# Rebalancing weight-residual work between the Pool and Vector engines, with reordered tensor, scalar and vector steps in the first block's attention and convolution phase and new weight-split positions in the second block's scan

A Trainium2 kernel in raw Bass, reviewed for correctness before it was run.

## The reference

~~~python
import jax, jax.numpy as jnp
from jax import lax
import numpy as np
import math
D_MODEL = 1024
BATCH = 1
SEQ = 512
DEPTH = 1
ATTN_HEADS = 8
HEAD_DIM = 64
ATTN_WIDTH = ATTN_HEADS * HEAD_DIM
CONV_WIDTH = D_MODEL - ATTN_WIDTH
CONV_KERNEL = 31
D_FF = 2816
FFN_KERNEL = 3
BLOCK_Q = 128
IN_WIDTH = 3 * ATTN_WIDTH + 2 * CONV_WIDTH
EPS = 1e-6
def rms_norm(x, g):
    xf = x.astype(jnp.float32)
    y = xf * lax.rsqrt(jnp.mean(xf * xf, axis=-1, keepdims=True) + EPS)
    return (y * g.astype(jnp.float32)).astype(x.dtype)
def layer_norm(x, g, b):
    xf = x.astype(jnp.float32)
    mu = jnp.mean(xf, axis=-1, keepdims=True)
    xc = xf - mu
    var = jnp.mean(xc * xc, axis=-1, keepdims=True)
    y = xc * lax.rsqrt(var + EPS) * g.astype(jnp.float32) + b.astype(jnp.float32)
    return y.astype(x.dtype)
def causal_depthwise_conv(x, w, b):
    k_width, channels = w.shape
    y = lax.conv_general_dilated(
        x, w[:, None, :].astype(x.dtype),
        window_strides=(1,), padding=[(k_width - 1, 0)],
        dimension_numbers=("NWC", "WIO", "NWC"),
        feature_group_count=channels)
    return y + b.astype(x.dtype)
def stick_breaking_attention(q, k, v):
    seq = q.shape[1]
    scale = q.shape[-1] ** -0.5
    outs = []
    for start in range(0, seq, BLOCK_Q):
        end = min(start + BLOCK_Q, seq)
        qb = q[:, start:end].astype(jnp.float32)
        kb = k[:, :end].astype(jnp.float32)
        vb = v[:, :end].astype(jnp.float32)
        z = jnp.einsum("bqhd,bkhd->bhqk", qb, kb) * scale
        t_idx = start + jnp.arange(end - start)[:, None]
        s_idx = jnp.arange(end)[None, :]
        mask = s_idx < t_idx
        log_beta = jax.nn.log_sigmoid(z)
        log_one_minus = jnp.where(mask, jax.nn.log_sigmoid(-z), 0.0)
        tail = lax.cumsum(log_one_minus, axis=3, reverse=True) - log_one_minus
        weights = jnp.where(mask, jnp.exp(log_beta + tail), 0.0)
        outs.append(jnp.einsum("bhqk,bkhd->bqhd", weights, vb))
    return jnp.concatenate(outs, axis=1).astype(v.dtype)
def first_inputs(seed: int = 0) -> dict:
    key = jax.random.key(seed)
    ks = jax.random.split(key, 16)
    f32 = jnp.float32
    out_scale = (2.0 * DEPTH) ** -0.5
    def nrm(k, shape, s):
        return jax.random.normal(k, shape, f32) * s
    return {
        "x": jax.random.normal(ks[0], (BATCH, SEQ, D_MODEL), f32),
        "norm1_g": 1.0 + nrm(ks[1], (DEPTH, D_MODEL), 0.02),
        "w_in": nrm(ks[2], (DEPTH, D_MODEL, IN_WIDTH), D_MODEL ** -0.5),
        "q_norm_g": 1.0 + nrm(ks[3], (DEPTH, HEAD_DIM), 0.02),
        "k_norm_g": 1.0 + nrm(ks[4], (DEPTH, HEAD_DIM), 0.02),
        "conv_dw_w": nrm(ks[5], (DEPTH, CONV_KERNEL, CONV_WIDTH), CONV_KERNEL ** -0.5),
        "conv_dw_b": nrm(ks[6], (DEPTH, CONV_WIDTH), 0.01),
        "conv_ln_g": 1.0 + nrm(ks[7], (DEPTH, CONV_WIDTH), 0.02),
        "conv_ln_b": nrm(ks[8], (DEPTH, CONV_WIDTH), 0.01),
        "w_out": nrm(ks[9], (DEPTH, D_MODEL, D_MODEL), D_MODEL ** -0.5 * out_scale),
        "norm2_g": 1.0 + nrm(ks[10], (DEPTH, D_MODEL), 0.02),
        "w_up": nrm(ks[11], (DEPTH, D_MODEL, 2 * D_FF), D_MODEL ** -0.5),
        "ffn_dw_w": nrm(ks[12], (DEPTH, FFN_KERNEL, D_FF), FFN_KERNEL ** -0.5),
        "ffn_dw_b": nrm(ks[13], (DEPTH, D_FF), 0.01),
        "w_down": nrm(ks[14], (DEPTH, D_FF, D_MODEL), D_FF ** -0.5 * out_scale),
    }
def first_block(x, norm1_g, w_in, q_norm_g, k_norm_g, conv_dw_w, conv_dw_b,
              conv_ln_g, conv_ln_b, w_out, norm2_g, w_up, ffn_dw_w, ffn_dw_b,
              w_down):
    bsz, seq, _ = x.shape
    splits = [ATTN_WIDTH, 2 * ATTN_WIDTH, 3 * ATTN_WIDTH, 3 * ATTN_WIDTH + CONV_WIDTH]
    for layer in range(DEPTH):
        h = rms_norm(x, norm1_g[layer])
        proj = h @ w_in[layer]
        q, k, v, glu_a, glu_b = jnp.split(proj, splits, axis=-1)
        q = rms_norm(q.reshape(bsz, seq, ATTN_HEADS, HEAD_DIM), q_norm_g[layer])
        k = rms_norm(k.reshape(bsz, seq, ATTN_HEADS, HEAD_DIM), k_norm_g[layer])
        v = v.reshape(bsz, seq, ATTN_HEADS, HEAD_DIM)
        attn = stick_breaking_attention(q, k, v).reshape(bsz, seq, ATTN_WIDTH)
        c = glu_a * jax.nn.sigmoid(glu_b)
        c = causal_depthwise_conv(c, conv_dw_w[layer], conv_dw_b[layer])
        c = jax.nn.silu(layer_norm(c, conv_ln_g[layer], conv_ln_b[layer]))
        mixed = jnp.concatenate([attn, c], axis=-1) @ w_out[layer]
        x = x + mixed
        h = rms_norm(x, norm2_g[layer])
        gate, val = jnp.split(h @ w_up[layer], 2, axis=-1)
        gate = jax.nn.silu(causal_depthwise_conv(gate, ffn_dw_w[layer], ffn_dw_b[layer]))
        x = x + (gate * val) @ w_down[layer]
    return x
MIX_WIDTH = D_MODEL
HG_HEADS = 4
HG_DK = 128
HG_DV = 128
HG_KEY_WIDTH = HG_HEADS * HG_DK
HG_VAL_WIDTH = HG_HEADS * HG_DV
HG_CHUNK = 64
ATT_HEADS = 8
ATT_KV_HEADS = 2
ATT_GROUP = ATT_HEADS // ATT_KV_HEADS
ATT_HD = 64
ATT_Q_WIDTH = ATT_HEADS * ATT_HD
ATT_KV_WIDTH = ATT_KV_HEADS * ATT_HD
WINDOW = 128
ATT_BLOCK = 128
HG_COLS = 2 * HG_KEY_WIDTH + 2 * HG_VAL_WIDTH
ATT_COLS = ATT_Q_WIDTH + 2 * ATT_KV_WIDTH
IN_COLS = HG_COLS + ATT_COLS
CONV_W = 3
def rmsnorm(x, w, eps=EPS):
    xf = x.astype(jnp.float32)
    inv = lax.rsqrt(jnp.mean(xf * xf, axis=-1, keepdims=True) + eps)
    return (xf * inv * w.astype(jnp.float32)).astype(x.dtype)
def hgrn2_chunkwise(q, k, v, log_f):
    B, S, H, DK = q.shape
    DV = v.shape[-1]
    n = S // HG_CHUNK
    def to_chunks(a):
        return a.astype(jnp.float32).reshape(B, n, HG_CHUNK, H, a.shape[-1]).transpose(1, 0, 3, 2, 4)
    qc, kc, vc, gc = to_chunks(q), to_chunks(k), to_chunks(v), to_chunks(log_f)
    causal = jnp.tril(jnp.ones((HG_CHUNK, HG_CHUNK), dtype=bool))[:, :, None]
    def step(state, inp):
        qi, ki, vi, gi = inp
        b = jnp.cumsum(gi, axis=2)
        rel = b[:, :, :, None, :] - b[:, :, None, :, :]
        decay = jnp.exp(jnp.where(causal, rel, -jnp.inf))
        scores = jnp.einsum('bhtk,bhsk,bhtsk->bhts', qi, ki, decay)
        intra = jnp.einsum('bhts,bhsv->bhtv', scores, vi)
        inter = jnp.einsum('bhtk,bhkv->bhtv', qi * jnp.exp(b), state)
        b_last = b[:, :, -1:, :]
        new_state = state * jnp.exp(b_last)[:, :, 0, :, None] + jnp.einsum(
            'bhsk,bhsv->bhkv', ki * jnp.exp(b_last - b), vi)
        return new_state, intra + inter
    state0 = jnp.zeros((B, H, DK, DV), jnp.float32)
    _, out = lax.scan(step, state0, (qc, kc, vc, gc))
    return out.transpose(1, 0, 3, 2, 4).reshape(B, S, H, DV)
def sliding_window_attention_with_sinks(q, k, v, sinks):
    B, S = q.shape[0], q.shape[1]
    nb = S // ATT_BLOCK
    scale = 1.0 / math.sqrt(ATT_HD)
    qb = q.astype(jnp.float32).reshape(B, nb, ATT_BLOCK, ATT_KV_HEADS, ATT_GROUP, ATT_HD)
    def band_keys(a):
        ap = jnp.pad(a.astype(jnp.float32), ((0, 0), (ATT_BLOCK, 0), (0, 0), (0, 0)))
        ap = ap.reshape(B, nb + 1, ATT_BLOCK, ATT_KV_HEADS, ATT_HD)
        return jnp.concatenate([ap[:, :-1], ap[:, 1:]], axis=2)
    kb, vb = band_keys(k), band_keys(v)
    scores = jnp.einsum('bnqhgd,bnkhd->bnhgqk', qb, kb) * scale
    qi = jnp.arange(ATT_BLOCK)[:, None]
    kj = jnp.arange(2 * ATT_BLOCK)[None, :]
    dist = qi + ATT_BLOCK - kj
    band = (dist >= 0) & (dist < WINDOW)
    key_pos = jnp.arange(nb)[:, None] * ATT_BLOCK + jnp.arange(2 * ATT_BLOCK)[None, :] - ATT_BLOCK
    mask = band[None] & (key_pos >= 0)[:, None, :]
    scores = jnp.where(mask[None, :, None, None], scores, -jnp.inf)
    sink = sinks.astype(jnp.float32).reshape(ATT_KV_HEADS, ATT_GROUP)[None, None, :, :, None, None]
    m = jnp.maximum(jnp.max(scores, axis=-1, keepdims=True), sink)
    p = jnp.exp(scores - m)
    denom = jnp.sum(p, axis=-1, keepdims=True) + jnp.exp(sink - m)
    out = jnp.einsum('bnhgqk,bnkhd->bnqhgd', p / denom, vb)
    return out.reshape(B, S, ATT_HEADS * ATT_HD)
def causal_depthwise_conv_2(a, w, b):
    C = a.shape[-1]
    y = lax.conv_general_dilated(
        a, w[:, None, :].astype(a.dtype), window_strides=(1,), padding=[(CONV_W - 1, 0)],
        dimension_numbers=('NWC', 'WIO', 'NWC'), feature_group_count=C)
    return y + b.astype(a.dtype)
def second_inputs(seed: int = 0) -> dict:
    key = jax.random.key(seed)
    ks = jax.random.split(key, 16)
    f32 = jnp.float32
    nrm = lambda k, shape, s: jax.random.normal(k, shape, f32) * s
    return {
        "x": jax.random.normal(ks[0], (BATCH, SEQ, D_MODEL), f32),
        "norm_mix_w": 1.0 + nrm(ks[1], (DEPTH, D_MODEL), 0.02),
        "w_in": nrm(ks[2], (DEPTH, D_MODEL, IN_COLS), D_MODEL ** -0.5),
        "b_attn": nrm(ks[3], (DEPTH, ATT_COLS), 0.02),
        "lb_logits": nrm(ks[4], (DEPTH + 1, HG_KEY_WIDTH), 0.1),
        "hg_norm_w": 1.0 + nrm(ks[5], (DEPTH, HG_DV), 0.02),
        "sinks": nrm(ks[6], (DEPTH, ATT_HEADS), 0.5),
        "w_out": nrm(ks[7], (DEPTH, MIX_WIDTH, D_MODEL), MIX_WIDTH ** -0.5),
        "norm_ffn_w": 1.0 + nrm(ks[8], (DEPTH, D_MODEL), 0.02),
        "w_gate": nrm(ks[9], (DEPTH, D_MODEL, D_FF), D_MODEL ** -0.5),
        "w_up": nrm(ks[10], (DEPTH, D_MODEL, D_FF), D_MODEL ** -0.5),
        "conv_w": nrm(ks[11], (DEPTH, CONV_W, D_FF), CONV_W ** -0.5),
        "conv_b": nrm(ks[12], (DEPTH, D_FF), 0.02),
        "w_down": nrm(ks[13], (DEPTH, D_FF, D_MODEL), D_FF ** -0.5),
        "final_norm_w": 1.0 + nrm(ks[14], (D_MODEL,), 0.02),
    }
def second_block(x, norm_mix_w, w_in, b_attn, lb_logits, hg_norm_w, sinks, w_out,
              norm_ffn_w, w_gate, w_up, conv_w, conv_b, w_down, final_norm_w):
    B, S, _ = x.shape
    lb_all = jnp.cumsum(jax.nn.softmax(lb_logits.astype(jnp.float32), axis=0), axis=0)[:DEPTH]
    h = x
    for l in range(DEPTH):
        u = rmsnorm(h, norm_mix_w[l])
        proj = u @ w_in[l]
        hq, hf, hi, hg, att = jnp.split(
            proj, [HG_KEY_WIDTH, 2 * HG_KEY_WIDTH, 2 * HG_KEY_WIDTH + HG_VAL_WIDTH, HG_COLS], axis=-1)
        lb = lb_all[l]
        f = lb + (1.0 - lb) * jax.nn.sigmoid(hf.astype(jnp.float32))
        log_f = jnp.log(f).reshape(B, S, HG_HEADS, HG_DK)
        k_hg = (1.0 - f).reshape(B, S, HG_HEADS, HG_DK)
        q_hg = hq.astype(jnp.float32).reshape(B, S, HG_HEADS, HG_DK) * (HG_DK ** -0.5)
        v_hg = hi.reshape(B, S, HG_HEADS, HG_DV)
        o_hg = hgrn2_chunkwise(q_hg, k_hg, v_hg, log_f)
        o_hg = rmsnorm(o_hg, hg_norm_w[l]).reshape(B, S, HG_VAL_WIDTH)
        o_hg = (o_hg * jax.nn.silu(hg.astype(jnp.float32))).astype(h.dtype)
        att = att + b_attn[l]
        aq, ak, av = jnp.split(att, [ATT_Q_WIDTH, ATT_Q_WIDTH + ATT_KV_WIDTH], axis=-1)
        o_att = sliding_window_attention_with_sinks(
            aq.reshape(B, S, ATT_HEADS, ATT_HD),
            ak.reshape(B, S, ATT_KV_HEADS, ATT_HD),
            av.reshape(B, S, ATT_KV_HEADS, ATT_HD),
            sinks[l]).astype(h.dtype)
        mix = jnp.concatenate([o_hg, o_att], axis=-1)
        h = h + mix @ w_out[l]
        v = rmsnorm(h, norm_ffn_w[l])
        gate = causal_depthwise_conv_2(v @ w_gate[l], conv_w[l], conv_b[l])
        h = h + (jax.nn.silu(gate) * (v @ w_up[l])) @ w_down[l]
    return rmsnorm(h, final_norm_w)
def setup_inputs(seed=0):
    out = dict(first_inputs(seed))
    for name, value in second_inputs(seed + 1).items():
        if name != "x":
            out[name + "_2"] = value
    return out
def reference(
    x, norm1_g, w_in, q_norm_g, k_norm_g, conv_dw_w, conv_dw_b, conv_ln_g, conv_ln_b, w_out,
    norm2_g, w_up, ffn_dw_w, ffn_dw_b, w_down, norm_mix_w_2, w_in_2, b_attn_2, lb_logits_2,
    hg_norm_w_2, sinks_2, w_out_2, norm_ffn_w_2, w_gate_2, w_up_2, conv_w_2, conv_b_2, w_down_2,
    final_norm_w_2,
):
    x = first_block(
        x, norm1_g, w_in, q_norm_g, k_norm_g, conv_dw_w, conv_dw_b, conv_ln_g, conv_ln_b, w_out,
        norm2_g, w_up, ffn_dw_w, ffn_dw_b, w_down,
    )
    return second_block(
        x, norm_mix_w_2, w_in_2, b_attn_2, lb_logits_2, hg_norm_w_2, sinks_2, w_out_2,
        norm_ffn_w_2, w_gate_2, w_up_2, conv_w_2, conv_b_2, w_down_2, final_norm_w_2,
    )
_drawn_inputs = setup_inputs
def setup_inputs(seed=0):
    import zlib
    import numpy as np
    out = dict(_drawn_inputs(seed))
    spreads = {}
    factors = {'norm1_g': 3.983,
     'q_norm_g': 8.0,
     'k_norm_g': 8.0,
     'conv_dw_b': 4.268,
     'conv_ln_g': 5.813,
     'conv_ln_b': 8.0,
     'norm2_g': 4.181,
     'ffn_dw_b': 8.0,
     'norm_mix_w_2': 3.323,
     'b_attn_2': 47.008,
     'hg_norm_w_2': 18.988,
     'sinks_2': 64.0,
     'norm_ffn_w_2': 12.406,
     'conv_b_2': 17.893,
     'final_norm_w_2': 22.957}
    for name, (base, spread) in spreads.items():
        noise = np.random.default_rng([zlib.crc32(name.encode()), seed]).standard_normal(out[name].shape)
        drawn = base * np.exp(spread * noise) if base else spread * noise
        out[name] = __import__('jax').numpy.asarray(drawn.astype(out[name].dtype))
    for name, factor in factors.items():
        out[name] = (out[name] * factor).astype(out[name].dtype)
    return out
~~~

## The kernel before

This version passed the check below.

Parts that the change does not touch are left out, as marked.

~~~python
from contextlib import ExitStack
import concourse.bass as bass
from concourse import mybir
ALU = mybir.AluOpType
ACT = mybir.ActivationFunctionType
F32 = mybir.dt.float32
F32R = mybir.dt.float32r
I32 = mybir.dt.int32
AX = mybir.AxisListType
P = 128
SEQ = 512
TT = SEQ // P
DM = 1024
KD = DM // P
DFF = 2816
KF = DFF // P
NUP = KF // 2
EPS = 1e-6
CK = 31
CT = 4
PAD = CK - 1
NEG = -1e30
U_IN, U_OUT, U_UP, U_DOWN = 0, 20, 28, 72
TURN_BANK = (6, 7, 4, 5)
U_IN2, U_OUT2, U_UP2, U_DOWN2, U_END = 94, 116, 124, 168, 190
C_N1, C_N2, C_NM, C_NF = 0, 8, 16, 24
C_CB, C_LG, C_LB, C_LL, C_HG = 32, 36, 40, 44, 52
C_FB, C_FB2, C_QG, C_KG, C_BA = 53, 75, 97, 98, 99
PROWS = (105, 66, 66, 124)
NPROW = 18
OUT_BANK = (0, 1, 2, 3, 6, 7, 2, 3)
AH = 8
Q_TILE, K_TILE = (4, 5, 0, 1), (6, 7, 2, 3)
QK_TILE = {8: 4, 9: 5, 10: 6, 11: 7, 12: 0, 13: 1, 14: 2, 15: 3}
SCALED = (4, 6, 5, 7, 0, 2, 1, 3)
SCALE_BANK = (0, 1, 2, 3, 7, 6, 7, 6)
VALUE_BANK = (7, 6, 7, 6)
GC = 27
FILL = (1, 3, 5, 7, 12, 17, 22, 27)
FILL_K = (4, 4) * 4 + (2, 2, 1, 2, 1) * 4
STATS = (0, 1, 4, 11, 14)
GATE_LEAD = (7, 9, 11, 13)
OWN_REST = {9: U_IN2 + 18, 12: U_IN2 + 19, 16: U_IN2 + 20, 20: U_IN2 + 21,
            22: U_OUT2, 24: U_OUT2 + 1, 28: U_OUT2 + 2, 32: U_OUT2 + 3}
ZOFF = (0, 640, 1024, 512)
ZLEN = (512, 384, 256, 128)
ZW = 1280
def hybrid_blocks_kernel(
    nc, x, norm1_g, w_in, q_norm_g, k_norm_g, conv_dw_w, conv_dw_b, conv_ln_g, conv_ln_b, w_out,
    norm2_g, w_up, ffn_dw_w, ffn_dw_b, w_down, norm_mix_w_2, w_in_2, b_attn_2, lb_logits_2,
    hg_norm_w_2, sinks_2, w_out_2, norm_ffn_w_2, w_gate_2, w_up_2, conv_w_2, conv_b_2, w_down_2,
    final_norm_w_2, out,
):
    with ExitStack() as ctx:
        def sb(name, shape, dt=F32, stack=ctx):
            return stack.enter_context(nc.sbuf_tensor(name, shape, dt))
        def sem(name):
            return ctx.enter_context(nc.semaphore(name))
        xT = sb("xT", [P, KD, SEQ])
        h_hi = sb("h_hi", [P, KD, SEQ], F32R)
        h_lo = sb("h_lo", [P, KD, SEQ], F32R)
        w_raw = sb("w_raw", [P, 2, 2 * DM])
        w_hi = sb("w_hi", [P, 4, DM], F32R)
        w_lo = sb("w_lo", [P, 4, DM], F32R)
        ident = sb("ident", [P, P])
        ones = sb("ones", [P, P])
        par = sb("par", [P, 4, P])
        small = sb("small", [P, 64])
        stat, rstd, ss0, mhalf = (small[:, 4 * n:4 * n + 4] for n in range(4))
        sinkb, gq8 = small[:, 16:24], small[:, 24:25]
        ssf = small[:, 32:40]
        sq = sb("sq", [P, 2, SEQ])
        diag = sb("diag", [P, TT, P])
        htmp = sb("htmp", [P, 2, SEQ])
# ... lines 75 to 131 left out
        ps = ctx.enter_context(nc.psum_tensor("ps", [P, 8, SEQ], F32))
        s_raw = [sem(f"s_raw{n}") for n in range(2)]
        s_hi = sem("s_hi")
        s_lo = sem("s_lo")
        s_used = sem("s_used")
        s_const = sem("s_const")
# ... lines 138 to 164 left out
        s_hlo = sem("s_hlo")
        s_take = sem("s_take")
        s_glu = sem("s_glu")
        s_tap = sem("s_tap")
        s_qsq = sem("s_qsq")
        s_qst = sem("s_qst")
# ... lines 171 to 281 left out
        def is_down(u):
            return U_DOWN <= u < U_IN2 or U_DOWN2 <= u < U_END
        block = ctx.enter_context(nc.Block())
        @block.sync
        def _(sp):
            def pair(p, src, at=None, first=False):
                slot = p % 2 if at is None else at
                if not first:
                    sp.wait_ge(s_lo, 2 * p - 2)
                sp.dma_start(w_raw[:, slot, :].rearrange("p (k n) -> p k n", n=src.shape[-1]),
                             src).then_inc(s_raw[slot], 16)
# ... lines 293 to 330 left out
            for n, c0 in enumerate((2560, 2048, 2304, 512, 768, 0, 256, 1024, 1280, 1536, 1792)):
                pair(U_IN2 // 2 + n, cols(w_in_2, c0))
            for n in range(4):
                pair(U_OUT2 // 2 + n, cols(w_out_2, 256 * n))
            up(w_gate_2, w_up_2, 0, U_UP2)
            sp.dma_start(gfin, final_norm_w_2.rearrange("(l n) -> l n", l=1).to_broadcast([P, DM])).then_inc(s_gf, 16)
# ... lines 337 to 349 left out
        def _(pool):
# ... lines 351 to 361 left out
            pool.memset(l32[:], 1.0 / 32).then_inc(s_const, 1)
            pool.wait_ge(s_const, 10)
            pool.affine_select(out=sel[:], in_=sel[:], compare_op=ALU.is_ge, fill=0.0, base=0,
                               pattern=[[0, 4], [-64, 32]], channel_multiplier=1).then_inc(s_const, 1)
            pool.affine_select(out=nmask[:], in_=nmask[:], compare_op=ALU.is_gt, fill=NEG, base=0,
                               pattern=[[1, P]], channel_multiplier=-1).then_inc(s_const, 1)
            pool.affine_select(out=ntri_f[:], in_=ntri_f[:], compare_op=ALU.is_ge, fill=0.0, base=0,
                               pattern=[[-1, P]], channel_multiplier=1).then_inc(s_const, 1)
            pool.wait_ge(s_const, 13)
            pool.affine_select(out=sel[:], in_=sel[:], compare_op=ALU.is_ge, fill=0.0, base=63,
                               pattern=[[0, 4], [64, 32]], channel_multiplier=-1).then_inc(s_const, 1)
            for t in range(TT):
                pool.wait_ge(s_v0, t + 1)
                pool.tensor_tensor(rstd[:, t:t + 1], stat[:, t:t + 1], mhalf[:, t:t + 1], ALU.pow).then_inc(s_r0, 1)
            def rest(at, i=0):
                pool.wait_ge(s_hi, at + 4 * i + 1)
                down = is_down(at)
                pool.tensor_tensor(unit_view(w_lo, at, down), unit_raw(at, down),
                                   unit_view(w_hi, at, down).bitcast(F32), ALU.subtract).then_inc(s_lo, 1)
            def rests(u0, n):
                if n >= 8:
                    with pool.Fori(0, n // 4) as i:
                        for c in range(4):
                            rest(u0 + c, i)
                    u0, n = u0 + 4 * (n // 4), n % 4
                for c in range(n):
                    rest(u0 + c)
            def inverse_root(n):
                pool.wait_ge(s_var, n)
                pool.tensor_tensor(rstd[:], stat[:], mhalf[:], ALU.pow).then_inc(s_rstd, 1)
            pool.wait_ge(s_lo, 2)
            rests(U_IN + 2, 2)
            rests(U_IN + 4, 16)
            rests(U_OUT, 4)
            inverse_root(1)
            def add_squares(n, m):
                pool.wait_ge(s_sq, 8 * (n - 1) + m + 1)
                if m > 1:
                    pool.wait_ge(s_acc, 5 * (n - 1) + m - 1)
                pool.tensor_tensor(htmp[:, 0, :], htmp[:, 0, :], sq[:, m % 2, :], ALU.add).then_inc(s_acc, 1)
            def projected(n, u0):
                for m in range(KD - 1):
                    rests(u0 + m, 1)
                    if 1 <= m <= 5:
                        add_squares(n, m)
            projected(1, U_OUT + 4)
            inverse_root(2)
            rests(U_UP + 3, 1)
            rests(U_UP + 4, 40)
            rests(U_DOWN, 22)
            rests(U_IN2, 2)
            for m in range(1, 6):
                add_squares(2, m)
            inverse_root(3)
            pool.wait_ge(s_diag, 3)
            rests(U_IN2 + 2, 2)
            pool.wait_ge(s_used, U_IN2)
            steps = [s_gc, 0]
            def link(ins):
                steps[1] += 1
                ins.then_inc(s_gc, 1)
                pool.wait_ge(s_gc, steps[1])
            link(pool.memset(lmask[:], 0))
            for lv in range(7):
                m = 1 << lv
# ... lines 427 to 440 left out
            assert steps[1] == GC
            rests(U_IN2 + 4, 14)
            def times_queries(i):
                j, m = i // 8, 1 << (i % 8 - 1)
# ... lines 445 to 452 left out
            inverse_root(7)
            projected(3, U_OUT2 + 4)
            inverse_root(8)
            rests(U_UP2 + 3, 1)
            rests(U_UP2 + 4, 40)
            rests(U_DOWN2, 22)
            for t in range(TT):
                pool.wait_ge(s_var, 9 + t)
# ... lines 461 to 465 left out
        def _(act):
# ... lines 467 to 503 left out
            for i in range(2):
                for c in range(4):
                    u = 4 * i + c
                    act.wait_ge(s_used, u + 1)
                    if c < 2:
                        act.activation(cy[:, 2 * i + c, :], ps[:, c, :], ACT.Sigmoid).then_inc(s_take, 1)
                    else:
                        act.activation(glu[:, 2 * i + c - 2, PAD:PAD + SEQ], ps[:, c, :], ACT.Copy).then_inc(s_take, 1)
                    lead(u + 4)
            def take_qk(u, bank):
                act.wait_ge(s_used, u + 1)
                act.activation(qk[:, QK_TILE[u], :], ps[:, bank, :], ACT.Copy).then_inc(s_take, 1)
            def square_qk(u, n):
                act.wait_ge(s_take, n)
                act.activation(sqk(u % 4), qk[:, QK_TILE[u], :], ACT.Square).then_inc(s_qsq, 1)
            def scale_root(g):
# ... lines 520 to 522 left out
                act.activation(nvar[:, 1, :], nvar[:, 1, :], ACT.Exp, scale=-0.5).then_inc(s_qr, 1)
            def value(t):
                if t < TT - 1:
                    act.wait_ge(s_vt, t + 1)
                else:
                    act.wait_ge(s_used, 20)
                act.activation(vtok[:, t, :], ps[:, VALUE_BANK[t], :], ACT.Copy).then_inc(s_vc, 1)
            def front(h):
                z = zslot(h)
                act.wait_ge(s_z, h + 1)
                if h >= 6:
                    act.wait_ge(s_pv, 1)
                act.activation(z, zps(h), ACT.Abs).then_inc(s_ab, 1)
                act.wait_ge(s_ab, 2 * h + 1)
                act.activation(z, z, ACT.Exp, scale=-1.0).then_inc(s_ab, 1)
                act.wait_ge(s_ab, 2 * h + 2)
                act.activation(z, z, ACT.Ln, bias=1.0).then_inc(s_l, 1)
            def weights(h):
                act.wait_ge(s_tail, h + 1)
                act.activation(zslot(h), zps(h), ACT.Exp).then_inc(s_w, 1)
            def attended_hi(p):
                act.wait_ge(s_pv, p + 1)
                act.activation(h_hi[:, p, :], ps[:, 7, :], ACT.Copy).then_inc(s_mhi, 1)
            for u in range(8, 12):
                take_qk(u, u % 4)
                if u < 11:
                    lead(u + 4)
                square_qk(u, u + 1)
            lead(15)
            table(6)
            scale_root(0)
            take_qk(12, 6)
            lead(16)
            act.wait_ge(s_qst, 1)
            square_qk(12, 13)
            take_qk(13, 7)
            lead(17)
            square_qk(13, 14)
            front(0)
            front(1)
            take_qk(14, 6)
            lead(18)
            square_qk(14, 15)
            weights(0)
            take_qk(15, 7)
            square_qk(15, 16)
            lead(19)
            weights(1)
            scale_root(1)
            front(2)
            front(3)
            value(0)
            value(1)
            weights(2)
            weights(3)
            front(4)
            front(5)
            value(2)
            value(3)
            lead(20)
            lead(21)
            weights(4)
            lead(22)
            lead(23)
            weights(5)
            attended_hi(0)
            front(6)
            attended_hi(1)
            front(7)
# ... lines 592 to 685 left out
            def take(n, out_ap, in_ap, func=ACT.Copy, **kw):
                act.wait_ge(s_used, U_IN2 + n + 1)
                act.activation(out_ap, in_ap, func, **kw).then_inc(s_take2, 1)
            lead(U_IN2 + 4)
            act.wait_ge(s_kv, 2)
            take(0, kT[:, 0, :], ps[:, 0, :], ACT.Identity, bias=bias(4))
# ... lines 692 to 694 left out
            for half in range(2):
                act.dma_start(kT[64 * half:64 * half + 64, 1, :],
                              kT[64 - 64 * half:128 - 64 * half, 0, :]).then_inc(s_ks, 16)
            lead(U_IN2 + 5)
            def queries(c):
                take(2 + c, aq[:, c, :], ps[:, (c + 2) % 4, :], ACT.Identity, bias=bias(c))
                lead(U_IN2 + 6 + c)
            queries(0)
            queries(1)
# ... lines 704 to 724 left out
            for n in range(8):
# ... lines 726 to 729 left out
                if n == 7:
                    lead(U_IN2 + 10 + n)
                if n < 4:
                    take(6 + n, kk[:, n, :], ps[:, n, :])
                else:
                    take(6 + n, qq[:, n - 4, :], ps[:, n - 4, :], scale=float(P) ** -0.5)
                if n < 7:
                    lead(U_IN2 + 10 + n)
                for half in range(1 if n < 2 else 0, 2):
                    act.wait_ge(s_tr, n + 1)
# ... lines 740 to 762 left out
                    if j >= 2:
                        act.wait_ge(s_yn, j - 1)
                    act.activation(htmp[:, j % 2, :], ps[:, 6, :], ACT.Copy).then_inc(s_oc, 1)
                    act.wait_ge(s_oc, 2 * j + 1)
                    act.activation(sq[:, j % 2, :], htmp[:, j % 2, :], ACT.Square).then_inc(s_oc, 1)
            def copy_between(j):
                act.wait_ge(s_ofp, j + 1)
                if j >= 2:
                    act.wait_ge(s_pvh, j - 1)
                act.activation(off[:, j % 2, 0:4, :].rearrange("p c n -> p (c n)"), ps[:, 6, :], ACT.Copy).then_inc(s_ofc, 1)
                act.activation(off[:, j % 2, 4:6, :].rearrange("p c n -> p (c n)"), ps[:, 7, 0:2 * P], ACT.Copy).then_inc(s_ofc, 1)
            for i in range(32):
                j, lv = i // 8, i % 8
                if lv == 0 and j:
                    copy_between(j - 1)
                if lv == 0:
                    between(j)
                if lv:
                    act.wait_ge(s_dif, 7 * j + lv)
                    act.activation(ee[:, i % 3, :], ee[:, i % 3, :], ACT.Exp).then_inc(s_e, 1)
                if j:
                    after(i - 8)
                if i in FILL:
                    t = FILL.index(i)
                    if t < 3:
                        act.wait_ge(s_vh, t + 1)
                        act.activation(vh[:, t, :], ps[:, t, :], ACT.Copy).then_inc(s_take2, 1)
                    elif t == 3:
                        act.wait_ge(s_used, U_IN2 + 18)
                        act.activation(vh[:, t, :], ps[:, t, :], ACT.Copy).then_inc(s_take2, 1)
                    else:
                        take(14 + t, aq[:, t - 4, :], ps[:, t - 4, :])
                        lead(U_OUT2 + t - 4)
                if i in GATE_LEAD:
                    lead(U_IN2 + 18 + GATE_LEAD.index(i))
            copy_between(3)
            act.wait_ge(s_take2, 22)
            for j in range(4):
                act.activation(aq[:, j, :], aq[:, j, :], ACT.Silu).then_inc(s_gsil, 1)
            after(26)
            for j in range(4):
                act.wait_ge(s_g2, j + 1)
                act.activation(h_hi[:, j, :], kk[:, j, :], ACT.Copy).then_inc(s_g2hi, 1)
            projected(3, U_OUT2 + 4, C_NF)
            ffn(1, U_UP2, 2, C_FB2)
            down(4, U_DOWN2, False)
            def token_squares(t, half):
                act.wait_ge(s_x, 24 + 2 * t + half + 1)
                if t:
                    act.wait_ge(s_ssf, 2 * t + half - 1)
                act.activation(chunks(cv[:, half, :]), tok(t, half), ACT.Square, scale=1.0 / 32.0,
                               accum_out=ssf[:, 2 * t + half:2 * t + half + 1]).then_inc(s_ssf, 1)
            def token_scaled(t):
                act.wait_ge(s_rstd, 9 + t)
                act.activation(chunks(obuf[:, 2 * t + 1, :]), tok(t, 1), ACT.Copy, scale=rstd[:, t:t + 1]).then_inc(s_rs, 1)
            for t in range(TT):
                token_squares(t, 0)
                if t:
                    token_scaled(t - 1)
                token_squares(t, 1)
            act.wait_ge(s_rstd, 12)
            act.wait_ge(s_yg, 2)
            act.activation(obuf[:, 7, :], obuf[:, 7, :], ACT.Copy, scale=rstd[:, 3:4]).then_inc(s_fin3, 1)
        @block.vector
        def _(dve):
            counts = {}
            def link(ins, s, base=0):
# ... lines 830 to 857 left out
            token_scale(3)
            def rest(at):
                dve.wait_ge(s_hi, at + 1)
                dve.tensor_tensor(unit_view(w_lo, at, False), unit_raw(at, False),
                                  unit_view(w_hi, at, False).bitcast(F32), ALU.subtract).then_inc(s_lo, 1)
            for k in range(KD):
                if k < 2:
                    rest(k)
                dve.wait_ge(s_hhi, k + 1)
                dve.scalar_tensor_tensor(h_lo[:, k, :], ps[:, 4 + k % 4, :], par[:, 0, C_N1 + k:C_N1 + k + 1],
# ... lines 868 to 887 left out
            def normalize(n, rb_n, gcol, bank):
                def rest(k):
                    dve.wait_ge(s_hhi, KD * n + k + 1)
                    dve.tensor_tensor(h_lo[:, k, :], htmp[:, k % 2, :], h_hi[:, k, :].bitcast(F32),
                                      ALU.subtract).then_inc(s_hlo, 1)
                dve.wait_ge(s_rb, rb_n)
                for k in range(KD):
# ... lines 895 to 898 left out
                    if k >= 1:
                        rest(k - 1)
                rest(KD - 1)
            def gain_lo(n, gcol, ks):
                for k in ks:
# ... lines 904 to 907 left out
            def gate(i):
                dve.wait_ge(s_take, 4 * i + 4)
                for c in range(2):
                    j = 2 * i + c
# ... lines 912 to 914 left out
            def tap(i, n, c):
                j = 2 * i + c
                total = ps[:, 6 + c, :] if i == 0 else cy[:, j, :]
                if n == 0:
                    dve.tensor_scalar(total, glu[:, j, 0:SEQ], par[:, 3, j:j + 1],
                                      par[:, 0, C_CB + j:C_CB + j + 1], ALU.mult, ALU.add).then_inc(s_tap, 1)
                    return
                dve.wait_ge(s_tap, 2 * CK * i + 2 * n + c - 1)
                dve.scalar_tensor_tensor(cy[:, j, :] if n == PAD else total, glu[:, j, n:n + SEQ],
                                         par[:, 3, 4 * n + j:4 * n + j + 1], total,
                                         ALU.mult, ALU.add).then_inc(s_tap, 1)
            def taps(i, n0, n1):
                for n in range(n0, n1):
                    for c in range(2):
# ... lines 929 to 936 left out
                link(dve.tensor_scalar(nvar[:, 2, :], nvar[:, 2, :], -0.5, 1.5, ALU.mult, ALU.add), s_qv)
                link(dve.tensor_tensor(nvar[:, 1, :], nvar[:, 1, :], nvar[:, 2, :], ALU.mult), s_qv)
            def scale_qk(n):
                j = SCALED[n]
                w = gq8[:, 0:1] if j in Q_TILE else par[:, 0, C_KG:C_KG + 1]
                dve.wait_ge(s_qb, n + 1)
                dve.scalar_tensor_tensor(qk[:, j, :], qk[:, j, :], w, ps[:, SCALE_BANK[n], :],
                                         ALU.mult, ALU.mult).then_inc(s_qn, 1)
            def head(h):
                z = zslot(h)
                dve.wait_ge(s_l, h + 1)
                link(dve.scalar_tensor_tensor(z, zps(h), 0.0, z, ALU.max, ALU.add), s_sp)
                if h >= 2:
                    dve.wait_ge(s_tail, h - 1)
                link(dve.tensor_copy(sp_hi[:, h % 2, :], z), s_sp)
                dve.tensor_tensor(sp_lo[:, h % 2, :], z, sp_hi[:, h % 2, :].bitcast(F32),
                                  ALU.subtract).then_inc(s_spl, 1)
            def attended_lo(p):
                dve.wait_ge(s_mhi, p + 1)
                dve.tensor_tensor(h_lo[:, p, :], ps[:, 7, :], h_hi[:, p, :].bitcast(F32),
                                  ALU.subtract).then_inc(s_mlo, 1)
            gate(0)
            taps(0, 0, CK)
            gate(1)
            taps(1, 0, 2)
            scale_variance(0)
            taps(1, 2, 3)
            scale_refine(0)
            taps(1, 3, 4)
            dve.wait_ge(s_cdve, 5)
            for n in range(4):
                scale_qk(n)
            taps(1, 4, 10)
            head(0)
            head(1)
            taps(1, 10, 14)
            scale_variance(1)
            taps(1, 14, 15)
            scale_refine(1)
            taps(1, 15, 16)
            head(2)
            head(3)
            taps(1, 16, 19)
            scale_qk(4)
            scale_qk(5)
            taps(1, 19, 21)
            scale_qk(6)
            scale_qk(7)
            taps(1, 21, 26)
            head(4)
            head(5)
            taps(1, 26, CK)
            attended_lo(0)
            dve.wait_ge(s_lp0, 1)
            dve.tensor_copy(nvar[:, 0, :], ps[:, 6, :]).then_inc(s_lpd, 1)
            dve.wait_ge(s_mean, 1)
            for c in range(CT):
                dve.tensor_tensor(cy[:, c, :], cy[:, c, :], ps[:, 6, :], ALU.subtract).then_inc(s_lc, 1)
            head(6)
            attended_lo(1)
            head(7)
            attended_lo(2)
            dve.wait_ge(s_stat, 1)
            variance(ps[:, 6, 0:TT], CT * P)
            spread(1)
            dve.wait_ge(s_rb, 1)
            for c in range(CT):
                dve.tensor_tensor(cy[:, c, :], cy[:, c, :], ps[:, 6, :], ALU.mult).then_inc(s_ly, 1)
            attended_lo(3)
            for c in range(CT):
                dve.wait_ge(s_chi, c + 1)
                dve.tensor_tensor(h_lo[:, CT + c, :], cy[:, c, :], h_hi[:, CT + c, :].bitcast(F32),
                                  ALU.subtract).then_inc(s_clo, 1)
            def residual(m, bank, sem, value):
                dve.wait_ge(sem, value)
                dve.tensor_tensor(xT[:, m, :], xT[:, m, :], ps[:, bank, :], ALU.add).then_inc(s_x, 1)
            def norm(n, rb_n, gcol):
                dve.wait_ge(s_stat, STATS[n] + 3)
                variance(ps[:, 4, 0:TT], DM)
                if gcol is not None:
                    spread(rb_n)
                    normalize(n, rb_n, gcol, 5)
            def norm_later(n, rb_n, gcol, lay):
                gain_lo(n, gcol, range(1, KD))
                dve.wait_ge(s_stat, STATS[n] + 3)
                variance(ps[:, 4, 0:TT], DM)
                spread(rb_n)
                if lay:
                    dve.wait_ge(s_scaled, 4 * NUP)
                dve.wait_ge(s_rb, rb_n)
                dve.tensor_copy(rbs[:], ps[:, 5, :]).then_inc(s_rbs, 1)
# ... lines 1028 to 1063 left out
            RAW_LO = (1, 3, 4, 6)
# ... lines 1065 to 1068 left out
            def down(end):
                for m in range(KD - 1):
                    residual(m, (m + 4) % 8, s_out, m + 1)
                    if m in RAW_LO:
                        raw_lo(RAW_LO.index(m))
                residual(KD - 1, 3, s_used, end)
                raw_lo(4)
                raw_lo(5)
            ffn(0)
            down(U_IN2)
            dve.wait_ge(s_stat, STATS[2] + 3)
            variance(ps[:, 4, 0:TT], DM)
# ... lines 1081 to 1087 left out
            for n in range(2):
                dve.wait_ge(s_used, U_IN2 + n + 1)
                dve.tensor_tensor(ps[:, n, :], ps[:, n, :], rbs[:], ALU.mult).then_inc(s_kv, 1)
            l0, l1 = (par[:, 0, C_LL + 4 * r:C_LL + 4 * r + 4] for r in range(2))
# ... lines 1092 to 1217 left out
            for i in range(34):
# ... lines 1219 to 1224 left out
                if i in OWN_REST:
                    rest(OWN_REST[i])
                if i < 32:
                    if i % 8 == 0:
# ... lines 1229 to 1254 left out
            for m in range(KD):
                residual(m, m % 4, s_used, U_OUT2 + m + 1)
                if m == 2:
                    gain_lo(3, C_NF, range(1))
# ... lines 1259 to 1303 left out
        def _(pe):
# ... lines 1305 to 1314 left out
            def unit(at, bank, i=0, own=False):
                pe.wait_ge(s_lo, at + 4 * i + 1)
                for k in range(KD):
                    unit_mms(bank, at, k, k == 0, k == KD - 1, used=(k == KD - 1), own=own)
            def pair_first(at, n, banks, before=None, raw=False, own=False):
                pe.wait_ge(s_lo, at + 2)
                for k in range(KD):
                    if before and k in before:
# ... lines 1323 to 1355 left out
            def spread(n, bank):
                pe.wait_ge(s_diag, n)
                pe.matmul(ps[:, bank, :], ones[:], diag[:].rearrange("p t n -> p (t n)"),
                          start=True, stop=True, skip_group_check=True).then_inc(s_rb, 1)
            pe.wait_ge(s_lo, 1)
            for k in range(KD):
                pe.wait_ge(s_hlo, k + 1)
                for c in range(2):
                    if k == 0 and c == 1:
                        pe.wait_ge(s_lo, 2)
                    unit_mms(c, U_IN + c, k, k == 0, k == KD - 1, used=(k == KD - 1))
                if k < 4:
                    scaled_transposes(k + 4)
# ... lines 1369 to 1373 left out
            pe.transpose(ps[:, 5, 0:P], sel[:].rearrange("p a n -> p (a n)"), ident[:]).then_inc(s_pp, 1)
            unit(U_IN + 2, 2)
            pe.wait_ge(s_par, 5)
            unit(U_IN + 3, 3)
            for u in range(4, 12):
                pe.wait_ge(s_take, u - 3)
                unit(U_IN + u, u % 4)
            def values(t, done, ks=range(KD), bank=None):
                bank = t if bank is None else bank
# ... lines 1383 to 1395 left out
            def spread_scale(n):
# ... lines 1397 to 1402 left out
                pe.matmul(ps[:, SCALE_BANK[n], :], selT[row:row + 32, :], nvar[row:row + 32, 1, :],
                          start=True, stop=True, skip_group_check=True).then_inc(s_qb, 1)
            def scores(heads):
                for h in heads:
                    if h >= 2:
# ... lines 1408 to 1418 left out
            def tails(h):
                pe.wait_ge(s_spl, h + 1)
                for b in range(4):
                    for b2 in range(b, 4):
                        o = ZOFF[b] + P * (b2 - b)
                        for part in (sp_hi, sp_lo):
                            mm = pe.matmul(zps(h)[:, o:o + ZLEN[b2]], (ntri if b2 == b else nones)[:],
                                           part[:, h % 2, ZOFF[b2]:ZOFF[b2] + ZLEN[b2]],
                                           start=False, stop=False, skip_group_check=True)
                mm.then_inc(s_tail, 1)
            def outputs(p):
                pe.wait_ge(s_w, 2 * p + 2)
                if p:
# ... lines 1432 to 1439 left out
            def sums(bank, src, start, done):
                for t in range(TT):
                    mm = pe.matmul(ps[:, bank, t:t + 1], src[:, t * P:(t + 1) * P], ones[:, 0:1],
                                   start=(start and t == 0), stop=done, skip_group_check=True)
                mm.then_inc(s_stat, 1)
            def part(u, bank, ks):
                pe.wait_ge(s_lo, U_IN + u + 1)
                for k in ks:
                    unit_mms(bank, U_IN + u, k, k == 0, k == KD - 1, used=(k == KD - 1))
            def mix(m, ks, first, last):
                pe.wait_ge(s_lo, U_OUT + m + 1)
                for k in ks:
                    unit_mms(OUT_BANK[m], U_OUT + m, k, first and k == ks[0], last and k == ks[-1],
                             used=(last and k == ks[-1]))
            def value_rows(t, ks=range(KD)):
                if ks[0] == 0:
                    pe.wait_ge(s_lo, 20)
                    if t == 0:
                        pe.wait_ge(s_take, 16)
                    elif t == 1:
                        pe.wait_ge(s_qv, 6)
                    else:
                        pe.wait_ge(s_qn, 5 + t)
                values(t, s_vt, ks, VALUE_BANK[t])
            def channel_sums(weight, src, sem):
                for c in range(CT):
                    mm = pe.matmul(ps[32 * c:32 * c + 32, 6, :], weight, src(c), start=True, stop=True,
                                   skip_group_check=True)
                mm.then_inc(sem, 1)
            pe.wait_ge(s_tap, 2 * CK)
            part(12, 6, range(4))
            statistics(0, 4)
            part(12, 6, range(4, 8))
            part(13, 7, range(4))
            pe.wait_ge(s_cdve, 6)
            for n in range(4):
                spread_scale(n)
            part(13, 7, range(4, 8))
            pe.wait_ge(s_qn, 4)
            scores((0, 1))
            pe.wait_ge(s_take, 13)
            part(14, 6, range(8))
            pe.wait_ge(s_take, 14)
            part(15, 7, range(4))
            tails(0)
            part(15, 7, range(4, 8))
            tails(1)
            pe.wait_ge(s_take, 15)
            statistics(1, 6)
            scores((2, 3))
            value_rows(0)
            value_rows(1)
            tails(2)
            spread_scale(4)
            spread_scale(5)
            tails(3)
            spread_scale(6)
            spread_scale(7)
            value_rows(2, range(4))
            pe.wait_ge(s_qn, 8)
            scores((4, 5))
            value_rows(2, range(4, 8))
            value_rows(3)
            tails(4)
            tails(5)
            pe.wait_ge(s_vc, 4)
            outputs(0)
            pe.wait_ge(s_tap, 4 * CK)
            channel_sums(lnone[:], lambda c: cy[:, c, :], s_lp0)
            scores((6, 7))
            pe.wait_ge(s_lpd, 1)
            pe.matmul(ps[:, 6, :], l32[:], nvar[:, 0, :], start=True, stop=True, skip_group_check=True).then_inc(s_mean, 1)
            outputs(1)
            tails(6)
            outputs(2)
            pe.wait_ge(s_lsq, CT)
            channel_sums(ones[:, 0:32], sqk, s_lp)
            tails(7)
            pe.wait_ge(s_lpc, 1)
            for t in range(TT):
                mm = pe.matmul(ps[:, 6, t:t + 1], nvar[:, 2, t * P:(t + 1) * P], l32[:, 0:1],
                               start=(t == 0), stop=True, skip_group_check=True)
            mm.then_inc(s_stat, 1)
            pe.wait_ge(s_w, 7)
            pe.wait_ge(s_mlo, 3)
            for m in range(3):
                mix(m, range(3), True, False)
            spread(1, 6)
            outputs(3)
            mix(3, range(3), True, False)
            pe.wait_ge(s_mlo, 4)
            for m in range(4):
                mix(m, range(3, 4), False, False)
            def stream_sums(n, m):
                if m == 5:
                    pe.wait_ge(s_acc, 5 * n)
                    sums(4, htmp[:, 0, :], True, False)
                else:
                    pe.wait_ge(s_sq, 8 * (n - 1) + m + 1)
                    sums(4, sq[:, m % 2, :], False, m == KD - 1)
            pe.wait_ge(s_clo, CT)
            for m in range(4):
                mix(m, range(4, KD), False, True)
            for m in range(4, KD):
                if m >= 6:
# ... lines 1545 to 1560 left out
            def ffn(lay, u0, n, rb_n):
# ... lines 1562 to 1565 left out
                pair_first(u0, n, (0, 1), {3: lambda: stream_sums(n, 7)}, own=True)
                pe.wait_ge(s_lo, u0 + 3)
                for k in range(KD):
                    if k == 4:
# ... lines 1570 to 1585 left out
            def down(lay, u0):
# ... lines 1587 to 1600 left out
                def ktile(at, k, i=0, first=False):
                    pe.wait_ge(s_lo, at + 4 * i + 1)
                    pe.wait_ge(s_alo, KF * lay + k + 1)
                    for m in range(KD):
# ... lines 1605 to 1618 left out
                else:
                    with pe.Fori(1, 5) as i:
                        for c in range(4):
                            ktile(u0 + c, 4 * i + c, i)
                pe.wait_ge(s_lo, u0 + KF)
                pe.wait_ge(s_alo, KF * (lay + 1))
                for m in range(KD):
# ... lines 1626 to 1649 left out
            pe.wait_ge(s_x, 14)
            pair_first(U_IN2, 2, (0, 1), {1: norm_sums, 3: lambda: spread(3, 5)}, raw=True)
            pe.wait_ge(s_x, 16)
            pair_first(U_IN2 + 2, 2, (2, 3))
            for c in range(2, 4):
                pe.wait_ge(s_take2, c - 1)
                unit(U_IN2 + 2 + c, c - 2)
                if c == 2:
                    pe.wait_ge(s_take2, 2)
# ... lines 1659 to 1683 left out
            def sliding_unit(n, ks):
                for k in ks:
                    unit_mms(n % 4, U_IN2 + 6 + n, k, k == 0, k == KD - 1, used=(k == KD - 1))
            for n in range(8):
                if 0 < n < 7:
                    sliding_scores(n + 1)
                pe.wait_ge(s_take2, (5, 6)[n] if n < 2 else n + 3)
                pe.wait_ge(s_lo, U_IN2 + 6 + n + 1)
                sliding_unit(n, range(3))
                if n == 0:
# ... lines 1694 to 1726 left out
            OFF_AT = (0, 4, 3)
# ... lines 1728 to 1748 left out
            def unit2(m, ks, first, last):
                for k in ks:
                    t_hi, t_lo, at = (h_hi, h_lo, k) if k < 4 else (m_hi, m_lo, k - 4)
                    whi, wlo = (unit_view(w, U_OUT2 + m, False)[:, k, :] for w in (w_hi, w_lo))
                    for n, (w, a) in enumerate(((whi, t_hi), (whi, t_lo), (wlo, t_hi))):
                        mm = pe.matmul(ps[:, m % 4, :], w, a[:, at, :], start=(first and k == ks[0] and n == 0),
# ... lines 1755 to 1757 left out
            def attention_part(m):
                pe.wait_ge(s_take2, 19 + m)
                pe.wait_ge(s_lo, U_OUT2 + m + 1)
                unit2(m, (4, 5, 6, 7), True, False)
            def fill(i):
# ... lines 1763 to 1770 left out
                if t < 4:
                    if i == 0:
                        pe.wait_ge(s_lo, U_IN2 + 18)
                    pe.wait_ge(s_take2, 10 + t + 1)
                    values(t, s_vh, ks)
                else:
                    at = U_IN2 + 14 + t
                    pe.wait_ge(s_lo, at + 1)
                    pe.wait_ge(s_take2, 14 + t - 3)
                    for k in ks:
# ... lines 1781 to 1804 left out
            for m in range(KD):
                if m < 4:
                    unit2(m, (3,), False, True)
                else:
                    pe.wait_ge(s_x, 16 + m - 3)
                    pe.wait_ge(s_lo, U_OUT2 + m + 1)
                    unit2(m, (4, 5, 6, 7, 0), True, False)
                    if m == KD - 1:
# ... lines 1813 to 1817 left out
_INS = ["x", "norm1_g", "w_in", "q_norm_g", "k_norm_g", "conv_dw_w", "conv_dw_b", "conv_ln_g", "conv_ln_b", "w_out",
# ... lines 1819 to 1821 left out
def kernel(**inputs):
# ... lines 1823 to 1827 left out
    for name in _INS:
        a = np.ascontiguousarray(inputs[name])
        arrays[f"in_{name}"] = a
        args.append(nc.dram_tensor(f"in_{name}", a.shape, mybir.dt.from_np(a.dtype), kind="ExternalInput").ap())
    args.append(nc.dram_tensor("out_dram", (1, SEQ, DM), F32, kind="ExternalOutput").ap())
# ... lines 1833 to 1836 left out
~~~

## The change

The change moves the low-part subtraction of the last two input-projection units from Pool to the Vector engine and holds Pool's output-projection subtractions until the convolution taps are finished. It rearranges projection pieces, head scores and the layer-norm sums on the tensor engine, with matching moves on ScalarE and VectorE, so that attention heads start earlier and waits are filled with other work. In the second block, all eight late weight splits come from one table indexed by loop step, in unit order, the four output units nearer to the step that consumes them.

~~~diff
--- before.py
+++ after.py
@@ -38,9 +38,10 @@
 GC = 27
 FILL = (1, 3, 5, 7, 12, 17, 22, 27)
 FILL_K = (4, 4) * 4 + (2, 2, 1, 2, 1) * 4
 STATS = (0, 1, 4, 11, 14)
-GATE_LEAD = (7, 9, 11, 13)
+UNIT_LEAD = {7: U_IN2 + 18, 9: U_IN2 + 19, 11: U_IN2 + 20, 13: U_IN2 + 21,
+             16: U_OUT2, 19: U_OUT2 + 1, 25: U_OUT2 + 2, 29: U_OUT2 + 3}
 OWN_REST = {9: U_IN2 + 18, 12: U_IN2 + 19, 16: U_IN2 + 20, 20: U_IN2 + 21,
             22: U_OUT2, 24: U_OUT2 + 1, 28: U_OUT2 + 2, 32: U_OUT2 + 3}
 ZOFF = (0, 640, 1024, 512)
 ZLEN = (512, 384, 256, 128)
@@ -390,9 +391,10 @@
                 pool.wait_ge(s_var, n)
                 pool.tensor_tensor(rstd[:], stat[:], mhalf[:], ALU.pow).then_inc(s_rstd, 1)
             pool.wait_ge(s_lo, 2)
             rests(U_IN + 2, 2)
-            rests(U_IN + 4, 16)
+            rests(U_IN + 4, 14)
+            pool.wait_ge(s_tap, 4 * CK)
             rests(U_OUT, 4)
             inverse_root(1)
             def add_squares(n, m):
                 pool.wait_ge(s_sq, 8 * (n - 1) + m + 1)
@@ -551,12 +553,12 @@
             lead(15)
             table(6)
             scale_root(0)
             take_qk(12, 6)
-            lead(16)
             act.wait_ge(s_qst, 1)
             square_qk(12, 13)
             take_qk(13, 7)
+            lead(16)
             lead(17)
             square_qk(13, 14)
             front(0)
             front(1)
@@ -791,11 +793,10 @@
                         act.wait_ge(s_used, U_IN2 + 18)
                         act.activation(vh[:, t, :], ps[:, t, :], ACT.Copy).then_inc(s_take2, 1)
                     else:
                         take(14 + t, aq[:, t - 4, :], ps[:, t - 4, :])
-                        lead(U_OUT2 + t - 4)
-                if i in GATE_LEAD:
-                    lead(U_IN2 + 18 + GATE_LEAD.index(i))
+                if i in UNIT_LEAD:
+                    lead(UNIT_LEAD[i])
             copy_between(3)
             act.wait_ge(s_take2, 22)
             for j in range(4):
                 act.activation(aq[:, j, :], aq[:, j, :], ACT.Silu).then_inc(s_gsil, 1)
@@ -965,35 +966,38 @@
             taps(1, 3, 4)
             dve.wait_ge(s_cdve, 5)
             for n in range(4):
                 scale_qk(n)
-            taps(1, 4, 10)
+            taps(1, 4, 9)
             head(0)
             head(1)
-            taps(1, 10, 14)
+            dve.wait_ge(s_lo, 18)
+            rest(U_IN + 18)
+            taps(1, 9, 12)
+            rest(U_IN + 19)
             scale_variance(1)
-            taps(1, 14, 15)
+            taps(1, 12, 13)
             scale_refine(1)
-            taps(1, 15, 16)
+            taps(1, 13, 15)
             head(2)
             head(3)
-            taps(1, 16, 19)
+            taps(1, 15, 17)
             scale_qk(4)
             scale_qk(5)
-            taps(1, 19, 21)
+            taps(1, 17, 19)
             scale_qk(6)
             scale_qk(7)
-            taps(1, 21, 26)
+            taps(1, 19, 28)
             head(4)
             head(5)
-            taps(1, 26, CK)
+            taps(1, 28, CK)
             attended_lo(0)
             dve.wait_ge(s_lp0, 1)
             dve.tensor_copy(nvar[:, 0, :], ps[:, 6, :]).then_inc(s_lpd, 1)
+            head(6)
             dve.wait_ge(s_mean, 1)
             for c in range(CT):
                 dve.tensor_tensor(cy[:, c, :], cy[:, c, :], ps[:, 6, :], ALU.subtract).then_inc(s_lc, 1)
-            head(6)
             attended_lo(1)
             head(7)
             attended_lo(2)
             dve.wait_ge(s_stat, 1)
@@ -1469,17 +1473,17 @@
             pe.wait_ge(s_tap, 2 * CK)
             part(12, 6, range(4))
             statistics(0, 4)
             part(12, 6, range(4, 8))
-            part(13, 7, range(4))
+            part(13, 7, range(8))
             pe.wait_ge(s_cdve, 6)
             for n in range(4):
                 spread_scale(n)
-            part(13, 7, range(4, 8))
+            pe.wait_ge(s_take, 13)
+            part(14, 6, range(4))
             pe.wait_ge(s_qn, 4)
             scores((0, 1))
-            pe.wait_ge(s_take, 13)
-            part(14, 6, range(8))
+            part(14, 6, range(4, 8))
             pe.wait_ge(s_take, 14)
             part(15, 7, range(4))
             tails(0)
             part(15, 7, range(4, 8))
@@ -1503,14 +1507,14 @@
             tails(4)
             tails(5)
             pe.wait_ge(s_vc, 4)
             outputs(0)
+            scores((6, 7))
             pe.wait_ge(s_tap, 4 * CK)
             channel_sums(lnone[:], lambda c: cy[:, c, :], s_lp0)
-            scores((6, 7))
+            outputs(1)
             pe.wait_ge(s_lpd, 1)
             pe.matmul(ps[:, 6, :], l32[:], nvar[:, 0, :], start=True, stop=True, skip_group_check=True).then_inc(s_mean, 1)
-            outputs(1)
             tails(6)
             outputs(2)
             pe.wait_ge(s_lsq, CT)
             channel_sums(ones[:, 0:32], sqk, s_lp)
~~~

## The check

The check is the build for the chip, then a run in the instruction-level simulator with its race detector on. The run must end, and the outputs must be finite and agree with the reference within bounds. The ways it can end:

A. it passes
B. a data race: two accesses to the same memory (SBUF, PSUM or DRAM) that nothing orders, a PSUM bank conflict among them
C. a semaphore race: a wait that different increments can meet, or an increment or clear that is not ordered with a wait and can change what the wait sees
D. deadlock or hang: instructions wait on each other for ever, whether the build finds the cycle, the simulator stops, or the run times out
E. NaN or inf turns up in an output or on the way
F. wrong values: finite, but they differ from the reference by more than the check allows
G. a read of memory that was never written or still holds another tile's data, or an access out of bounds
H. the build refuses the kernel: no space, an operand or instruction that the hardware rules do not allow, or a check of the builder such as low-precision accumulation
I. the chip stops the program with an error

## The review, before the run

**`s_lo`, raised by two engines: the place that deserves the least trust.**
- `rests(U_IN + 4, 14)` makes three loop trips for units 4–15, then units 16 and 17. With units 0–3 that gives 18.
- VectorE executes `dve.wait_ge(s_lo, 18)`, then raises the count to 19 and 20.
- Pool resumes at unit 20 after `pool.wait_ge(s_tap, 4 * CK)`. The tap total is 2·31·2 = 124, and the last tap follows `rest(U_IN + 19)` in VectorE order.
- A second chain orders the same pair: values wait for `s_lo` 20, `s_used` reaches 20, `value(3)` completes, `lead(20)` raises `s_hi` to 21, and Pool's `rest` waits for that.
- No wait on `s_lo` can therefore be met by the wrong increment. DMA pairs 10 and 11 need 18 and 20, and both are reached.

**Deadlock around `rest(18)` and `rest(19)`.**
- Pool's units 16 and 17 need `lead(16)` and `lead(17)`. Both now precede `front(0)`, and raw pair 8 needs only `s_lo` 14.
- `lead(18)` follows `take_qk(14, 6)`, which needs `s_used` 15. PE reaches that after `scores((0, 1))` without any later VectorE result.
- `lead(19)` needs `weights(0)` and unit 15. These depend on `head(0)`, which VectorE issued earlier.
- `value_rows(0)` waits for `s_lo` 20, and nothing before `rest(U_IN + 19)` waits for a value row.
- Pool's hold on the taps delays units 20–23. `mix` first needs them after the taps, and VectorE needs none of them to finish the taps.

**Weight slots.**
- Unit 18 reuses slot 2 of `w_hi` and `w_lo` after `s_used` 15, and unit 19 reuses slot 3 after 16. Both conditions reach VectorE through `s_hi`.
- Raw slot 1 is refilled by pair 11 only at `s_lo` 20.
- `lead(16)` moves after `take_qk(13, 7)`, which is a stronger condition, and `s_hi` order is unchanged.

**PE order and PSUM.**
- `part(14, 6, range(4))` starts bank 6 after `pe.wait_ge(s_take, 13)`, so unit 12 has been read out.
- Scores follow with `s_qn` 4. The score areas likely avoid banks 6 and 7, since the earlier order already ran tails between the halves of unit 15. The second half of unit 14 does not set start again.
- Bank 7 is rewritten only after `s_take` 14.
- `scores((6, 7))` no longer follows the tap wait. It needs the earlier weights to have read the score area, and those depend on `tails(4)` and `tails(5)`, already issued.
- `outputs(1)` writes bank 7 between the sums and the mean in bank 6. It needs `attended_lo(0)`, which VectorE executes before waiting for `s_lp0`.

**`head(6)` before `s_mean`.**
- It needs `front(6)`, hence scores 6 and `s_pv` 1, and `s_tail` 5. PE issues all of these before its `s_lpd` wait.
- `s_lpd` is raised before `head(6)`, so PE can produce the mean. `tails(6)` then finds `s_spl` 7.

**Tap ranges.** 0–2, 2–3, 3–4, 4–9, 9–12, 12–13, 13–15, 15–17, 17–19, 19–28 and 28–31 are contiguous and complete.

**Second block.**
- `UNIT_LEAD` issues units 112–119 in order at steps 7, 9, 11, 13, 16, 19, 25 and 29. The earlier order put unit 116 before 115.
- Each output-unit lead follows the take of the unit that used its slot: 12→16, 17→19, 22→25, 27→29.
- VectorE consumes them at steps 22, 24, 28 and 32, always at least three steps behind ScalarE's lead. The three-slot `ee` ring and the 34-step loop suggest a lag of two steps, so no cycle appears.
- Raw pairs 58 and 59 need `s_lo` 114 and 116, reached at VectorE steps 12 and 20.

**Numerics and operands.** The VectorE `rest` is the same subtraction on the same views, already used for units 0 and 1. Accumulation order within each bank is unchanged.

The remaining doubt lies in omitted wait lines and aliased buffers.

A 87%, B 4%, C 2%, D 4%, E 0.5%, F 1%, G 0.5%, H 0.5%, I 0.5%.

Forecast: A

## The result

The version passed the check. It also gave the right result on a Trainium2 chip.

## An earlier try

An earlier version of this change failed with a semaphore race:

~~~text
SemaphoreRace: DVE (I-2286) increments semaphore 103:s_lo from 18 to 19 and is not ordered after SP (I-95)'s wait for it >= 18, which can be met by Pool (I-356) (incremented it to 17), Pool (I-358) (incremented it to 18) and also by Pool (I-356) (incremented it to 17) and this update: on hardware the wait may pass after either.
~~~

From that version to this one:

~~~diff
--- before.py
+++ after.py
@@ -964,18 +964,19 @@
             taps(1, 2, 3)
             scale_refine(0)
             taps(1, 3, 4)
             dve.wait_ge(s_cdve, 5)
             for n in range(4):
                 scale_qk(n)
             taps(1, 4, 9)
             head(0)
             head(1)
+            dve.wait_ge(s_lo, 18)
             rest(U_IN + 18)
             taps(1, 9, 12)
             rest(U_IN + 19)
             scale_variance(1)
             taps(1, 12, 13)
             scale_refine(1)
             taps(1, 13, 15)
             head(2)
             head(3)
~~~

## Which parts matter

Each of these was run through the same check:

- the change without its part at lines 394 to 555 (from `rests(U_IN + 4, 16)`) of the kernel before: failed with a data race ("RaceCondition: Single-core race (core 0) / WRITE(w_hi) without proper synchronization with prior op READ(w_hi) which is Pool instruction #38, but this WRITE is only synchronized with Pool instructions through #35. / Prior Instruction I-340 :  PL TensorTensor wait:S[s_hi]>=R[Pool_tmp_337] out=[dt.float32r@w_lo_set:[[4096, 128], [1, 1024]]] in=[dt.float32@w_raw_set:[[4096, 128], [256, 8], [1, 128]], dt.float32@w_hi_set:[[4096, 128], [1, 1024]]] op=AluOpType.subtract  update:S[s_lo]++1")
- the change without its part at lines 969 to 992 (from `taps(1, 4, 10)`) of the kernel before: deadlocked ("DeadlockException: Deadlock detected! / simulate(): machine quiescent with 29 timeline(s) still parked — deadlock: /   core 0 I-2352: parked on SemWait { wait: SyncWait { sync_type: semaphore, id: 144, ant_name: Some("s_qb"), wait_mode: sem_ge_imm, wait_value: Some(5), wait_reg: None }, receive_overhead_ns: 7 }")
- the change without its part at lines 1477 to 1512 (from `part(13, 7, range(4, 8))`) of the kernel before: failed with a data race ("PsumBankConflict: PSUM bank conflict (core 0): Activation READ(ps) and the earlier PE WRITE(ps) both use PSUM bank 7, partitions 0-31, and nothing orders them: the earlier instruction is PE instruction #426 and engine Activation is only synchronized with PE instructions through #410. Two engines may not access one 2048-byte PSUM bank within the same 32-partition quadrant at the same time, reads included and whether or not their bytes overlap (here partitions 0-127 on PE and 0-127 on Activation): the bank is one single-ported RAM per partition and the har")

## Why

**Two engines raise `s_lo`.** This is the riskiest place, and the earlier try decides it.

- VectorE does the subtractions for units 0 and 1, and Pool those for 2 and 3, 4–15 in the loop, then 16 and 17. That makes 18.
- The sync engine's `sp.wait_ge(s_lo, 2 * p - 2)` asks for 18 when `p` is 10. Pair 10 overwrites raw slot 0, which held pair 8, units 16 and 17. So that 18 must mean that Pool has read unit 17.
- `rest(U_IN + 18)` itself waits only on `s_hi`, which does not show that Pool has finished units 16 and 17. Without `dve.wait_ge(s_lo, 18)`, VectorE's increment could stand in for Pool's 18th. The tool reported this as a `SemaphoreRace`: "on hardware the wait may pass after either".
- With that line, VectorE can only raise 18 to 19 and 19 to 20. It need not run after the sync engine's wait, because the count has already reached 18.

**Pool coming back.**

- `pool.wait_ge(s_tap, 4 * CK)` holds Pool until 124 tap increments. The last is issued after `rest(U_IN + 19)`, so Pool's increment for unit 20, to 21, comes after the counts 19 and 20.
- A second chain exists: `pe.wait_ge(s_lo, 20)`, `act.wait_ge(s_used, 20)` in `value(3)`, `lead(20)`, then Pool's `s_hi` wait for 21. Removing the tap wait alone was not run.
- Without the part at lines 394 to 555 of the kernel before, the check found a race on `w_hi`, with a Pool subtraction as the earlier reader. This is read from the code; the tool names the two accesses and how far they are ordered, not the increments.

**Somebody must supply 19 and 20.** Without the VectorE part the run deadlocked.

- In PE order, `value_rows(0)` with its wait for `s_lo` 20 stands before `spread_scale(4)`.
- In VectorE order, `scale_qk(4)` waits for `s_qb` 5 and stands before the remaining taps.
- Pool waits for all the taps before it raises `s_lo` again.
- So PE lacks 20, VectorE lacks PE's fifth spread, and Pool lacks VectorE's taps. The printed park on `s_qb`, value 5, fits. The other parked waits are not printed.

In the full change `rest(U_IN + 19)` precedes `scale_qk(4)`, so the cycle is cut.

**Moved PE work.**

- Unit 14 starts in bank 6 only after `pe.wait_ge(s_take, 13)`, and unit 15 in bank 7 after `pe.wait_ge(s_take, 14)`.
- `head(6)` now precedes the wait for `s_mean`. Its scores are issued before PE waits for `s_lpd`, and `s_lpd` is raised before `head(6)`.
- Without the part at lines 1477 to 1512 of the kernel before, the check found a `PsumBankConflict` in bank 7 between a ScalarE read and an earlier PE write.

**Not settled.** The message does not name the ScalarE read, and the helper lines that hold several waits are left out. The `UNIT_LEAD` part was not run alone. By reading, it issues units 112–119 in ascending order, each two to seven steps before the matching `OWN_REST` step.

## On a chip

The version also gave the right result on a Trainium2 chip, but one correct run does not prove that every ordering holds under other timing. The Trainium skill's "PSUM — Partial Sum Buffer" page says that colliding readers can get wrong data near the edge of the overlap window even without an error, so for bank 7 the simulator's ordering check is the stronger evidence.

## The review in hindsight

The forecast was right. The deciding step was the count of `s_lo`: 18 from units 0–17, then `dve.wait_ge(s_lo, 18)`, then 19 and 20 from VectorE, then Pool held by the tap total. The earlier try confirms that the review put its least trust in the right place. Its check that no value row is needed before `rest(U_IN + 19)` concerns the same wait, `value_rows(0)` on `s_lo` 20, on which, by reading, PE hung in the run without the VectorE part.

Two pieces were thinner. The review named pair 10's need for 18 but did not say what it protects: unit 17 in raw slot 0, which a borrowed increment would expose. On bank 7 it checked the `s_take` 14 wait and, for `outputs(1)`, VectorE's `attended_lo(0)`, which itself waits for `s_mhi` and so covers ScalarE's read in `attended_hi(0)`. It did not go through all of ScalarE's reads of that bank, such as those in `value`, and the run without the PE part failed on a ScalarE read that the message does not identify. Some of the waits concerned are in lines left out, so a full trace was not possible.

## What to carry to other kernels

When part of a counted job moves to a second engine that raises the same semaphore, find every wait on that count and make sure no increment of the new engine can stand in for one still owed by the old engine. Here a wait for the old engine's total so far, before the new engine's first increment, removed the reported race. Check the other direction too: that the old engine's later increments cannot stand in for the new engine's. Then check that the handed-over increments come early enough in the new engine's program, and that the old engine no longer makes them. Edits to several engines' orders can depend on each other: here the run without the VectorE part deadlocked.
